# Layer 0's first projection moved into the startup plan, with the ctx-half modulation reworked

A Trainium2 kernel in Tile, reviewed for correctness before it was run.

## The reference

~~~python
import math
import jax
import jax.numpy as jnp
from jax import lax
import numpy as np
D_MODEL = 1024
BATCH = 1
SEQ = 256
DEPTH = 2
GRID_W = 64
CTX_LEN = 256
HEAD_DIM = 64
N_HEADS = D_MODEL // 128
N_KV_HEADS = N_HEADS // 4
GQA_GROUP = N_HEADS // N_KV_HEADS
ATTN_WIDTH = N_HEADS * HEAD_DIM
KV_WIDTH = N_KV_HEADS * HEAD_DIM
WINDOW = 128
BLOCK = 128
ROPE_THETA = 10000.0
HYENA_ORDER = 2
HYENA_WIDTH = D_MODEL // 4
SHORT_CONV = 3
FILTER_BANDS = 16
FILTER_EMB = 2 * FILTER_BANDS + 1
FILTER_HIDDEN = 64
DECAY_TARGET = 1e-2
FAST_DECAY_PCT = 0.3
SLOW_DECAY_PCT = 1.5
FNET_WIDTH = D_MODEL // 4
FNET_GROUPS = 4
FNET_GROUP_DIM = FNET_WIDTH // FNET_GROUPS
N_BRANCHES = 3
Q_END = ATTN_WIDTH
K_END = Q_END + KV_WIDTH
V_END = K_END + KV_WIDTH
HY_END = V_END + (HYENA_ORDER + 1) * HYENA_WIDTH
FN_END = HY_END + FNET_WIDTH
IN_WIDTH = FN_END + N_BRANCHES * D_MODEL
D_FF = 256 * ((8 * D_MODEL // 3 + 255) // 256)
N_EXPERTS = 8
TOP_K = 2
EPS = 1e-6
kernel_name = "hybrid_dit_swa_hyena_fnet_moe"
def rms_norm(x, g):
    xf = x.astype(jnp.float32)
    y = xf * lax.rsqrt(jnp.mean(jnp.square(xf), axis=-1, keepdims=True) + EPS)
    return (y * g.astype(jnp.float32)).astype(x.dtype)
def modulate(x, g, shift, scale):
    return rms_norm(x, g) * (1 + scale[:, None, :]) + shift[:, None, :]
def adaln(cond, w, b, i):
    lo, hi = 3 * i * D_MODEL, 3 * (i + 1) * D_MODEL
    mod = jax.nn.silu(cond) @ w[:, lo:hi] + b[lo:hi]
    return jnp.split(mod, 3, axis=-1)
def axial_rope_tables(L):
    rows = L // GRID_W
    r, col = jnp.meshgrid(jnp.arange(rows), jnp.arange(GRID_W), indexing="ij")
    pos = jnp.stack([r.reshape(-1), col.reshape(-1)], axis=-1).astype(jnp.float32)
    n_freq = HEAD_DIM // 4
    inv = ROPE_THETA ** (-jnp.arange(n_freq, dtype=jnp.float32) / n_freq)
    ang = pos[:, :, None] * inv
    return jnp.cos(ang), jnp.sin(ang)
def apply_axial_rope(x, cos, sin):
    B, L, H, _ = x.shape
    xf = x.astype(jnp.float32).reshape(B, L, H, 2, 2, HEAD_DIM // 4)
    x1, x2 = xf[..., 0, :], xf[..., 1, :]
    c, s = cos[None, :, None], sin[None, :, None]
    out = jnp.stack([x1 * c - x2 * s, x1 * s + x2 * c], axis=-2)
    return out.reshape(B, L, H, HEAD_DIM).astype(x.dtype)
def q_heads(pr, q_gain):
    B, L, _ = pr.shape
    return rms_norm(pr[..., :Q_END].reshape(B, L, N_HEADS, HEAD_DIM), q_gain)
def kv_heads(pr_kv, k_gain):
    B, L, _ = pr_kv.shape
    k = rms_norm(pr_kv[..., :KV_WIDTH].reshape(B, L, N_KV_HEADS, HEAD_DIM), k_gain)
    v = pr_kv[..., KV_WIDTH:].reshape(B, L, N_KV_HEADS, HEAD_DIM)
    return k, v
def softmax_with_sink(s, sink):
    m = jnp.maximum(jnp.max(s, axis=-1, keepdims=True), sink)
    p = jnp.exp(s - m)
    return p / (jnp.sum(p, axis=-1, keepdims=True) + jnp.exp(sink - m))
def latent_window_attention(q, k, v, k_ctx, v_ctx, sink):
    B, L, _, _ = q.shape
    nb = L // BLOCK
    qb = q.reshape(B, nb, BLOCK, N_KV_HEADS, GQA_GROUP, HEAD_DIM)
    def band(t):
        tp = jnp.pad(t, ((0, 0), (BLOCK, BLOCK), (0, 0), (0, 0)))
        tp = tp.reshape(B, nb + 2, BLOCK, N_KV_HEADS, HEAD_DIM)
        return jnp.concatenate([tp[:, :-2], tp[:, 1:-1], tp[:, 2:]], axis=2)
    kb, vb = band(k), band(v)
    scale = HEAD_DIM ** -0.5
    s_loc = jnp.einsum("bnqhgd,bnjhd->bnhgqj", qb, kb,
                       preferred_element_type=jnp.float32) * scale
    qpos = jnp.arange(nb)[:, None, None] * BLOCK + jnp.arange(BLOCK)[None, :, None]
    kpos = (jnp.arange(nb)[:, None, None] - 1) * BLOCK + jnp.arange(3 * BLOCK)[None, None, :]
    mask = (jnp.abs(qpos - kpos) <= WINDOW) & (kpos >= 0) & (kpos < L)
    s_loc = jnp.where(mask[None, :, None, None], s_loc, -jnp.inf)
    s_ctx = jnp.einsum("bnqhgd,bjhd->bnhgqj", qb, k_ctx,
                       preferred_element_type=jnp.float32) * scale
    s = jnp.concatenate([s_loc, s_ctx], axis=-1)
    sk = sink.astype(jnp.float32).reshape(N_KV_HEADS, GQA_GROUP)[None, None, :, :, None, None]
    p = softmax_with_sink(s, sk).astype(v.dtype)
    n_loc = 3 * BLOCK
    o = (jnp.einsum("bnhgqj,bnjhd->bnqhgd", p[..., :n_loc], vb)
         + jnp.einsum("bnhgqj,bjhd->bnqhgd", p[..., n_loc:], v_ctx))
    return o.reshape(B, L, ATTN_WIDTH)
def context_attention(q, k, v, sink):
    B, C, _, _ = q.shape
    qg = q.reshape(B, C, N_KV_HEADS, GQA_GROUP, HEAD_DIM)
    s = jnp.einsum("bqhgd,bjhd->bhgqj", qg, k,
                   preferred_element_type=jnp.float32) * HEAD_DIM ** -0.5
    sk = sink.astype(jnp.float32).reshape(N_KV_HEADS, GQA_GROUP)[None, :, :, None, None]
    p = softmax_with_sink(s, sk).astype(v.dtype)
    o = jnp.einsum("bhgqj,bjhd->bqhgd", p, v)
    return o.reshape(B, C, ATTN_WIDTH)
def hyena_filter_spectrum(L, w1, b1, fr1, w2, b2, fr2, w3):
    f32 = jnp.float32
    t = jnp.linspace(0.0, 1.0, L, dtype=f32)[:, None]
    w = 2.0 * math.pi * jnp.arange(L, dtype=f32)[:, None] / L
    fb = jnp.linspace(1e-4, FILTER_BANDS - 1, FILTER_BANDS, dtype=f32)
    z = jnp.concatenate([t, jnp.cos(fb * w), -jnp.sin(fb * w)], axis=-1)
    h = jnp.sin(fr1.astype(f32) * (z @ w1.astype(f32) + b1.astype(f32)))
    h = jnp.sin(fr2.astype(f32) * (h @ w2.astype(f32) + b2.astype(f32)))
    h = (h @ w3.astype(f32)).reshape(L, 2, HYENA_ORDER, HYENA_WIDTH)
    deltas = jnp.abs(jnp.linspace(math.log(DECAY_TARGET) / SLOW_DECAY_PCT,
                                  math.log(DECAY_TARGET) / FAST_DECAY_PCT,
                                  HYENA_WIDTH, dtype=f32))
    h = h * jnp.exp(-t * deltas)[:, None, None, :]
    k = jnp.concatenate([h[:, 0], jnp.zeros_like(h[:1, 0]), h[:0:-1, 1]], axis=0)
    k = k / jnp.sum(jnp.abs(k), axis=0, keepdims=True)
    return jnp.fft.rfft(k, axis=0)
def hyena_mixer(u, conv_w, conv_b, k_spec, bias):
    L = u.shape[1]
    uc = lax.conv_general_dilated(u, conv_w, window_strides=(1,),
                                  padding=((SHORT_CONV // 2, SHORT_CONV // 2),),
                                  dimension_numbers=("NWC", "WIO", "NWC"),
                                  feature_group_count=u.shape[-1]) + conv_b
    *gates, z = jnp.split(uc.astype(jnp.float32), HYENA_ORDER + 1, axis=-1)
    for o, gate in enumerate(gates):
        zc = jnp.fft.irfft(jnp.fft.rfft(z, n=2 * L, axis=1) * k_spec[None, :, o],
                           n=2 * L, axis=1)[:, :L]
        z = gate * (zc + bias[o].astype(jnp.float32) * z)
    return z.astype(u.dtype)
def fnet_mixer(u):
    B, L, _ = u.shape
    ug = u.astype(jnp.float32).reshape(B, L, FNET_GROUPS, FNET_GROUP_DIM).transpose(0, 2, 1, 3)
    y = jnp.fft.fft2(ug, norm="ortho").real
    return y.transpose(0, 2, 1, 3).reshape(B, L, FNET_WIDTH).astype(u.dtype)
def merge_branches(pr, attn_o, hy_o, fn_o, w_pa, w_ph, w_pf, w_o):
    B, L, _ = pr.shape
    g = jax.nn.sigmoid(pr[..., FN_END:].reshape(B, L, N_BRANCHES, D_MODEL))
    m = (g[:, :, 0] * (attn_o @ w_pa) + g[:, :, 1] * (hy_o @ w_ph) + g[:, :, 2] * (fn_o @ w_pf))
    return m @ w_o
def swiglu(h, wg, wu, wd):
    return (jax.nn.silu(h @ wg) * (h @ wu)) @ wd
def moe_swiglu(h, w_router, wg, wu, wd):
    logits = jnp.einsum("bld,de->ble", h, w_router).astype(jnp.float32)
    top_val, top_idx = lax.top_k(logits, TOP_K)
    top_w = jax.nn.softmax(top_val, axis=-1)
    combine = jnp.einsum("blk,blke->ble", top_w,
                         jax.nn.one_hot(top_idx, N_EXPERTS, dtype=jnp.float32)).astype(h.dtype)
    out = jnp.zeros_like(h)
    for e in range(N_EXPERTS):
        out = out + combine[..., e:e + 1] * swiglu(h, wg[e], wu[e], wd[e])
    return out
def setup_inputs(seed: int = 0) -> dict:
    key = jax.random.key(seed)
    ks = iter(jax.random.split(key, 40))
    def nrm(shape, scale=1.0):
        return jax.random.normal(next(ks), shape, jnp.float32) * scale
    D, W, E, F = D_MODEL, HYENA_WIDTH, N_EXPERTS, D_FF
    n_dense, n_moe = (DEPTH + 1) // 2, DEPTH // 2
    return {
        "x": nrm((BATCH, SEQ, D)),
        "c": nrm((BATCH, D)),
        "ctx": nrm((BATCH, CTX_LEN, D)),
        "c_ctx": nrm((D,)),
        "w_ada": nrm((DEPTH, D, 6 * D), 0.5 * D ** -0.5),
        "b_ada": nrm((DEPTH, 6 * D), 0.01),
        "norm1_g": 1.0 + nrm((DEPTH, D), 0.02),
        "norm2_g": 1.0 + nrm((DEPTH, D), 0.02),
        "w_in": nrm((DEPTH, D, IN_WIDTH), D ** -0.5),
        "q_norm_g": 1.0 + nrm((DEPTH, HEAD_DIM), 0.02),
        "k_norm_g": 1.0 + nrm((DEPTH, HEAD_DIM), 0.02),
        "attn_sink": nrm((DEPTH, N_HEADS), 0.5),
        "hy_conv_w": nrm((DEPTH, SHORT_CONV, 1, (HYENA_ORDER + 1) * W), SHORT_CONV ** -0.5),
        "hy_conv_b": nrm((DEPTH, (HYENA_ORDER + 1) * W), 0.02),
        "hy_filt_w1": nrm((DEPTH, FILTER_EMB, FILTER_HIDDEN), FILTER_EMB ** -0.5),
        "hy_filt_b1": nrm((DEPTH, FILTER_HIDDEN), 0.1),
        "hy_filt_freq1": 1.0 + nrm((DEPTH, FILTER_HIDDEN), 0.02),
        "hy_filt_w2": nrm((DEPTH, FILTER_HIDDEN, FILTER_HIDDEN), FILTER_HIDDEN ** -0.5),
        "hy_filt_b2": nrm((DEPTH, FILTER_HIDDEN), 0.1),
        "hy_filt_freq2": 1.0 + nrm((DEPTH, FILTER_HIDDEN), 0.02),
        "hy_filt_w3": nrm((DEPTH, FILTER_HIDDEN, 2 * HYENA_ORDER * W), FILTER_HIDDEN ** -0.5),
        "hy_bias": nrm((DEPTH, HYENA_ORDER, W)),
        "w_proj_attn": nrm((DEPTH, ATTN_WIDTH, D), ATTN_WIDTH ** -0.5),
        "w_proj_hyena": nrm((DEPTH, W, D), W ** -0.5),
        "w_proj_fnet": nrm((DEPTH, FNET_WIDTH, D), FNET_WIDTH ** -0.5),
        "w_out": nrm((DEPTH, D, D), D ** -0.5),
        "ffn_w_gate": nrm((n_dense, D, F), D ** -0.5),
        "ffn_w_up": nrm((n_dense, D, F), D ** -0.5),
        "ffn_w_down": nrm((n_dense, F, D), F ** -0.5),
        "moe_router": nrm((n_moe, D, E), D ** -0.5),
        "moe_w_gate": nrm((n_moe, E, D, F), D ** -0.5),
        "moe_w_up": nrm((n_moe, E, D, F), D ** -0.5),
        "moe_w_down": nrm((n_moe, E, F, D), F ** -0.5),
    }
def reference(x, c, ctx, c_ctx, w_ada, b_ada, norm1_g, norm2_g, w_in, q_norm_g, k_norm_g,
              attn_sink, hy_conv_w, hy_conv_b, hy_filt_w1, hy_filt_b1, hy_filt_freq1,
              hy_filt_w2, hy_filt_b2, hy_filt_freq2, hy_filt_w3, hy_bias, w_proj_attn,
              w_proj_hyena, w_proj_fnet, w_out, ffn_w_gate, ffn_w_up, ffn_w_down,
              moe_router, moe_w_gate, moe_w_up, moe_w_down):
    L = x.shape[1]
    C = ctx.shape[1]
    cos, sin = axial_rope_tables(L)
    cond_ctx = c_ctx[None, :]
    for l in range(DEPTH):
        last = l == DEPTH - 1
        filt = (hy_filt_w1[l], hy_filt_b1[l], hy_filt_freq1[l], hy_filt_w2[l], hy_filt_b2[l],
                hy_filt_freq2[l], hy_filt_w3[l])
        proj = (w_proj_attn[l], w_proj_hyena[l], w_proj_fnet[l], w_out[l])
        sh, sc, gt = adaln(c, w_ada[l], b_ada[l], 0)
        sh_c, sc_c, gt_c = adaln(cond_ctx, w_ada[l], b_ada[l], 0)
        h = modulate(x, norm1_g[l], sh, sc)
        h_c = modulate(ctx, norm1_g[l], sh_c, sc_c)
        pr = h @ w_in[l]
        q = apply_axial_rope(q_heads(pr, q_norm_g[l]), cos, sin)
        k, v = kv_heads(pr[..., Q_END:V_END], k_norm_g[l])
        k = apply_axial_rope(k, cos, sin)
        if last:
            k_c, v_c = kv_heads(h_c @ w_in[l][:, Q_END:V_END], k_norm_g[l])
        else:
            pr_c = h_c @ w_in[l]
            q_c = q_heads(pr_c, q_norm_g[l])
            k_c, v_c = kv_heads(pr_c[..., Q_END:V_END], k_norm_g[l])
        attn_o = latent_window_attention(q, k, v, k_c, v_c, attn_sink[l])
        hy_o = hyena_mixer(pr[..., V_END:HY_END], hy_conv_w[l], hy_conv_b[l],
                           hyena_filter_spectrum(L, *filt), hy_bias[l])
        fn_o = fnet_mixer(pr[..., HY_END:FN_END])
        y = merge_branches(pr, attn_o, hy_o, fn_o, *proj)
        x = x + gt[:, None, :] * y
        if not last:
            attn_c = context_attention(q_c, k_c, v_c, attn_sink[l])
            hy_c = hyena_mixer(pr_c[..., V_END:HY_END], hy_conv_w[l], hy_conv_b[l],
                               hyena_filter_spectrum(C, *filt), hy_bias[l])
            fn_c = fnet_mixer(pr_c[..., HY_END:FN_END])
            ctx = ctx + gt_c[:, None, :] * merge_branches(pr_c, attn_c, hy_c, fn_c, *proj)
        sh2, sc2, gt2 = adaln(c, w_ada[l], b_ada[l], 1)
        if l % 2 == 0:
            i = l // 2
            ffn = functools_partial_dense = (lambda t, i=i: swiglu(t, ffn_w_gate[i], ffn_w_up[i], ffn_w_down[i]))
        else:
            i = l // 2
            ffn = (lambda t, i=i: moe_swiglu(t, moe_router[i], moe_w_gate[i], moe_w_up[i],
                                            moe_w_down[i]))
        x = x + gt2[:, None, :] * ffn(modulate(x, norm2_g[l], sh2, sc2))
        if not last:
            sh2_c, sc2_c, gt2_c = adaln(cond_ctx, w_ada[l], b_ada[l], 1)
            ctx = ctx + gt2_c[:, None, :] * ffn(modulate(ctx, norm2_g[l], sh2_c, sc2_c))
    return x
_drawn_inputs = setup_inputs
def setup_inputs(seed=0):
    import zlib
    import numpy as np
    out = dict(_drawn_inputs(seed))
    spreads = {}
    factors = {'ctx': 3.394,
     'norm1_g': 4.817,
     'norm2_g': 15.837,
     'q_norm_g': 25.96,
     'k_norm_g': 25.989,
     'attn_sink': 8.0,
     'hy_conv_b': 4.686,
     'hy_filt_b1': 4.455,
     'hy_filt_freq1': 8.0,
     'hy_filt_b2': 4.534,
     'hy_filt_freq2': 8.0}
    for name, (base, spread) in spreads.items():
        noise = np.random.default_rng([zlib.crc32(name.encode()), seed]).standard_normal(out[name].shape)
        drawn = base * np.exp(spread * noise) if base else spread * noise
        out[name] = jnp.asarray(drawn.astype(out[name].dtype))
    for name, factor in factors.items():
        out[name] = (out[name] * factor).astype(out[name].dtype)
    return out
~~~

## The kernel before

This version passed the check below.

Parts that the change does not touch are left out, as marked.

~~~python
import math
from contextlib import ExitStack, contextmanager
import numpy as np
import concourse.bass as bass
import concourse.tile as tile
from concourse import mybir
F32 = mybir.dt.float32
F32R = mybir.dt.float32r
BF16 = mybir.dt.bfloat16
I32 = mybir.dt.int32
AF = mybir.ActivationFunctionType
OP = mybir.AluOpType
AX = mybir.AxisListType
D = 1024
KD = D // 128
L = 256
NH, NKV, HD = 8, 2, 64
HW = 256
E = 8
FF = 2816
NFG = FF // 256
NFK = FF // 128
EPS = 1e-6
TWO_PI = 2.0 * math.pi
MAGIC = 12582912.0
C1 = 6.28125
C2 = float(np.float32(np.round((TWO_PI - C1) * 2.0 ** 21) / 2.0 ** 21))
C3 = float(np.float32(TWO_PI - C1 - C2))
PI_LO = 3.1415925
NEG = -1e30
CAP = 128
NW = 34
SHIFT = 16
NZ = 24
XEARLY = 10
NKEPT = 8
EVERY = 2, 2
XRAW = 9
XHL = 1
AHEAD = 10
PLAN = "xxxxxxxxcwwlllfglllllcc", "nnnmnnnnnmta01nta", "nfnn0a1a0ga1a0a1a0a", "ahh00hh1hh1011h01h1"
IDC, LTC, ONE_C, IOC = 0, 128, 256, 384
class Run:
    def __init__(self, b, parts):
        self.b, self.parts = b, parts
        self.items, self.chains = [], []
        self.before = None
        self.count = 0
        self.live = 0
        self.last = None
    def item(self, chunks, mms, evac, same=False):
        if same:
            ch = self.last
        else:
            ch = [dict(src=c, get=None, users=0) for c in chunks]
        for c in ch:
            c["users"] += 1
        self.last = ch
        self.items.append((ch, mms, evac))
    def keep(self, src):
        c = dict(src=src, get=None, users=1)
        self.items.append(([c], [], lambda ps: self.b.ready.append(c["get"])))
    def tick(self):
        if self.before:
            self.before()
        self.count += 1
        for c in list(self.chains):
            if next(c, self) is self:
                self.chains.remove(c)
    def load(self, c):
        c["get"] = self.b.chunk(*c["src"])
        self.live += 1
    def ahead(self):
        for ch, _, _ in self.items:
            for c in ch:
                if c["get"] is None:
                    if self.live >= 3:
                        return
                    self.load(c)
    def go(self):
        self.ahead()
        while self.items:
# ... lines 83 to 86 left out
            ps = self.b.mm() if mms else None
            for i, mm in enumerate(mms):
                mm(ps, [c["get"] for c in ch])
                if i < len(mms) - 1 and self.parts > 1:
# ... lines 91 to 100 left out
class Builder:
# ... lines 102 to 104 left out
    def pool(self, name, bufs=1, **kw):
        return self.es.enter_context(self.tc.tile_pool(name=name, bufs=bufs, **kw))
    def W(self, dt=F32, name="w", shift=0):
        return self.work.tile([128, 512 + 4 * SHIFT], dt, name=name, tag="w")[:, shift:shift + 512]
    def WS(self, dt=F32):
        return self.W(dt, shift=SHIFT)
    def X(self, dt=F32):
        return self.xp.tile([128, 512], dt, name="x", tag="x", bufs=8)
# ... lines 113 to 123 left out
    def Z(self, dt=F32):
        return self.acts.tile([128, 512], dt, name="z", tag="z") if self.acts else self.V(dt)
    def mm(self):
        return self.psum.tile([128, 512], F32, name="mm", tag="mm", bufs=3)
    def ax(self):
        return self.psum.tile([128, 512], F32, name="ax", tag="ax", bufs=4)
    def copy(self, out, in_):
        self.nc.scalar.activation(out, in_, AF.Copy)
    def split(self, src, hi, lo, scale=None):
        if scale is None:
            self.nc.scalar.activation(hi, src, AF.Copy)
            self.nc.vector.tensor_tensor(lo, src, hi.bitcast(F32), OP.subtract)
        else:
            self.nc.scalar.activation(hi, src, AF.Copy, scale=scale)
            self.nc.vector.scalar_tensor_tensor(lo, src, scale, hi.bitcast(F32), OP.mult, OP.subtract)
    def halves(self, t, n, scale=None, new=None):
        new = new or self.V
        hi, lo = new(F32R), new(F32R)
        self.split(t[:, :n], hi[:, :n], lo[:, :n], scale)
        return hi, lo
    def mm3(self, out, lhs, rhs, start, stop):
# ... lines 145 to 159 left out
    def prefetch(self, x):
        def step():
            raw = self.early.tile([128, 1024], F32, name="raw", tag="raw", bufs=XEARLY)
# ... lines 163 to 165 left out
    def raw(self):
        return self.stream.tile([128, 1024], F32, name="raw", tag="raw", bufs=4)
    def next(self, src, nk):
        return self.ready.pop(0) if self.ready else self.chunk(src, nk)
    def chunk(self, src, nk, cols=512):
# ... lines 171 to 174 left out
        else:
            raw = rp.tile([128, 1024], F32, name="raw", tag="raw", bufs=nraw)
# ... lines 177 to 179 left out
        hi = pool.tile([128, 1024], F32R, name="whi", tag="whi", bufs=nhl)
        lo = pool.tile([128, 1024], F32R, name="wlo", tag="wlo", bufs=nhl)
# ... lines 182 to 188 left out
    def constants(self):
        nc, a = self.nc, self.a
        cp = self.cp
        self.ct = cp.tile([128, KD, 2], F32, name="cT")
        nc.sync.dma_start(self.ct, a["cT"])
        self.fsc = cp.tile([128, 4], F32, name="fsc")
# ... lines 195 to 197 left out
        self.cst = cp.tile([128, 512], F32, name="cst")
# ... lines 199 to 202 left out
        self.mhalf = cp.tile([128, 8], F32, name="mhalf")
        nc.vector.memset(self.mhalf, -0.5)
        self.cs = cp.tile([128, KD, 32], F32, name="cs")
        nc.vector.memset(self.cs, 0.0)
        nc.scalar.activation(self.cs[:, :, 0:2], self.ct, AF.Silu)
        self.acc = cp.tile([128, 512], F32, name="acc")
        self.mod = [cp.tile([128, 2, 48], F32, name=f"mod{l}") for l in range(2)]
        self.A = [[cp.tile([128, 2, KD], F32, name=f"A{l}{i}") for i in range(2)] for l in range(2)]
        self.vec = cp.tile([128, 2, 40], F32, name="vec")
        self.bada = cp.tile([128, 2, 48], F32, name="bada")
    def constants2(self):
# ... lines 214 to 216 left out
        self.identr = cp.tile([128, 128], F32R, name="identr")
        self.copy(self.identr, self.ident)
        self.pick = cp.tile([128, 2, 32], F32, name="pick")
# ... lines 220 to 222 left out
        self.identb = cp.tile([128, 128], BF16, name="identb")
        self.copy(self.identb, self.ident)
        t = self.W()
        self.gqk = t[:, 0:256].rearrange("p (l i d) -> p l i d", l=2, i=2)
        for i, n in enumerate(("q_norm_g", "k_norm_g")):
            dma(self.gqk[:, :, i, :], a[n].rearrange("(o l) h -> o l h", o=1).to_broadcast([128, 2, HD]))
        self.rope = t[:, 256:512].rearrange("p (t i d) -> p t i d", t=2, i=2)
# ... lines 230 to 232 left out
        self.maskb = cp.tile([128, 2, 128], BF16, name="maskb")
        self.copy(self.maskb, mk[:, :256].rearrange("p (t k) -> p t k", t=2))
        self.sink = cp.tile([128, 2, NH], F32, name="sink")
        dma(self.sink, a["attn_sink"].rearrange("(o l) h -> o l h", o=1).to_broadcast([128, 2, NH]))
        self.ltrib, self.onesb = (cp.tile([128, 128], BF16, name=f"tri{i}") for i in range(2))
        self.copy(self.ltrib, self.ltri)
        self.copy(self.onesb, self.ones)
        self.low8 = cp.tile([128, 8, 8], F32, name="low8")
        dma(self.low8, a["low8"])
        self.wr = cp.tile([128, KD, E], F32, name="wr")
        dma(self.wr, a["router"])
    def ada_load(self, k):
        if k < 6:
            t = self.adap.tile([128, 2048], F32, name="w_mod", tag="w_mod", bufs=6)
# ... lines 247 to 259 left out
    def ada_steps(self, l, g, wide=False):
        nc = self.nc
        st = {}
        def step(k, xs):
            if k == 0 and xs[0] == 0:
                st["ps"] = self.psum.tile([128, 512], F32, name="ad", tag="ad", bufs=1)
# ... lines 266 to 291 left out
    def ada_rows(self, l, g, nv):
# ... lines 293 to 300 left out
        def add(k, x):
            for i, r in enumerate(st["raw"].pop((k, x))):
                j = 2 * x + i
                for v in range(nv):
                    c = self.cs[:, k, v:v + 1]
                    if k == 0:
                        st["acc"][v][j] = self.W()
                        nc.scalar.activation(st["acc"][v][j], r, AF.Copy, scale=c)
                    else:
                        a = st["acc"][v][j]
                        nc.vector.scalar_tensor_tensor(a, r, c, a, OP.mult, OP.add)
        def total():
            ps = self.psum.tile([128, 512], F32, name="ad", tag="ad", bufs=1)
# ... lines 314 to 354 left out
    def rsqrt(self, v, n):
        nc = self.nc
        nc.gpsimd.tensor_tensor(v[:, :n], v[:, :n], self.mhalf[:, :n], OP.pow)
        return v[:, :n]
    def new_h(self, new=None):
        new = new or self.V
        self.h = ([new(F32R) for _ in range(KD)], [new(F32R) for _ in range(KD)])
# ... lines 362 to 364 left out
    def rstd_steps(self, half, out):
        nc = self.nc
        c0 = 256 * half
        def first():
# ... lines 369 to 372 left out
            v = self.small.tile([128, 8], F32, name="var", tag="var", bufs=2)
            nc.vector.tensor_scalar(v[:, :2], ps[:, :2], 1.0 / D, EPS, OP.mult, OP.add)
            out.append(self.rsqrt(v, 2))
        def second():
            y = out.pop()
            out.append(self.ax())
            for j in range(2):
                nc.tensor.transpose(out[0][:, j * 128:(j + 1) * 128], y[:, j:j + 1].to_broadcast([128, 128]), self.ident)
        return [first, second]
    def hslices(self, half):
        h = self.hctx if half else self.h
        o = 0 if self.packed else 256 * half
        return [(h[0][k][:, o:o + 256], h[1][k][:, o:o + 256]) for k in range(KD)]
    def prenorm(self):
        nc = self.nc
        for k in range(KD):
            sq = self.W() if k else self.acc
            nc.scalar.activation(sq, self.x0[k], AF.Square)
            if k:
                nc.gpsimd.tensor_tensor(self.acc, self.acc, sq, OP.add)
            yield
        ps = self.ax()
        for j in range(4):
            nc.tensor.matmul(ps[:, j:j + 1], self.acc[:, j * 128:(j + 1) * 128], self.ones[:, 0:1], start=True, stop=True)
        v = self.small.tile([128, 8], F32, name="var", tag="var", bufs=2)
        nc.vector.tensor_scalar(v[:, :4], ps[:, :4], 1.0 / D, EPS, OP.mult, OP.add)
        y = self.rsqrt(v, 4)
        yield
        bc = self.ax()
        for j in range(4):
            nc.tensor.transpose(bc[:, j * 128:(j + 1) * 128], y[:, j:j + 1].to_broadcast([128, 128]), self.ident)
        yield
        self.xr = [self.W() for _ in range(KD)]
        for k in range(KD):
            nc.vector.tensor_tensor(self.xr[k], self.x0[k], bc, OP.mult)
            if k % 4 == 3:
                yield
    def modulate(self, l, i, half, k, f):
        nc = self.nc
        hi, lo = self.hslices(half)[k]
        sh = 0 if i == 0 else 24
        A, b = self.A[l][i][:, half, k:k + 1], self.mod[l][:, half, sh + k:sh + k + 1]
        nc.scalar.activation(hi, f, AF.Identity, bias=b, scale=A)
        nc.vector.tensor_scalar(f, f, A, b, OP.mult, OP.add)
        return lo, f, hi.bitcast(F32), OP.subtract
    def scaled(self, l, i, half, k):
        t = self.V()[:, :256]
        self.nc.scalar.activation(t, self.xT[k][half], AF.Copy, scale=self.A[l][i][:, half, k:k + 1])
        self.xs[half][k] = t
    def norm_steps(self, l, i, half):
        nc = self.nc
        out, late = [], []
        sh = 0 if i == 0 else 24
        def tile(k):
            t = self.xs[half][k]
            nc.vector.tensor_tensor(t, t, out[0][:, :256], OP.mult)
            hi, lo = self.hslices(half)[k]
            b = self.mod[l][:, half, sh + k:sh + k + 1]
            nc.scalar.activation(hi, t, AF.Identity, bias=b)
            late.append((lo, t, b, hi.bitcast(F32), OP.add, OP.subtract))
            while len(late) > (k < KD - 1):
                nc.vector.scalar_tensor_tensor(*late.pop(0))
        return self.rstd_steps(half, out) + [lambda k=k: tile(k) for k in range(KD)]
    def htok(self, k, j):
        h = self.h
        if self.packed and j > 1:
            h, j = self.hctx, j - 2
        return h[0][k][:, 128 * j:128 * j + 128], h[1][k][:, 128 * j:128 * j + 128]
    def group_K(self, chunks, rhs, cols, evac, pool, ntile=4, hooks={}):
        ps = [pool() for _ in range(ntile)]
        tot = sum(c[1] for c in chunks)
        k0 = 0
        for ci, (src, nk) in enumerate(chunks):
            get = self.next(src, nk)
            last = ci == len(chunks) - 1
            if ci in hooks:
                hooks[ci]()
            order = [(t, k) for t in range(ntile) for k in range(nk)] if last else \
                [(t, k) for k in range(nk) for t in range(ntile)]
            for t, k in order:
                kk = k0 + k
                self.mm3(ps[t][:, :cols], get(k, t * 128, t * 128 + 128), rhs(kk), start=(kk == 0), stop=(kk == tot - 1))
                if kk == tot - 1:
                    evac(t, ps[t])
            k0 += nk
    def tile_T(self, src, rhs, cols, evac, pool):
# ... lines 459 to 488 left out
    def order(self, ins, after):
        if after is not None:
            self.tc.add_manual_dep(ins.ins, after.ins.name, mybir.DependencyInfo(
                mybir.DependencyClass.NoSync, mybir.DependencyReason.DATA), reason="order")
    @contextmanager
    def in_order(self, only=None):
# ... lines 495 to 498 left out
        for i in bb.instructions[n:]:
# ... lines 500 to 502 left out
            if e is not None:
                self.tc.add_manual_dep(i, e.name, mybir.DependencyInfo(
# ... lines 505 to 537 left out
    def big(self, dt):
        return self.bigp.tile([128, 2048], dt, name="big", tag="big", bufs=2)
    def mid(self, dt=F32R):
        return self.bigp.tile([128, 1024], dt, name="mid", tag="mid", bufs=2)
# ... lines 542 to 573 left out
    def spectrum(self, l, Fm, F2, tabs):
# ... lines 575 to 588 left out
        def sums(tt):
            for op, lst in ((OP.add, S), (OP.subtract, Df)):
                r = self.W()
                nc.vector.tensor_tensor(r, *raw[tt], op)
                lst[tt] = r, self.W(F32R)
                self.copy(lst[tt][1], r)
        def rests(tt):
            for lst in (S, Df):
                r, hi = lst[tt]
                lo = self.W(F32R)
                nc.vector.tensor_tensor(lo, r, hi.bitcast(F32), OP.subtract)
                lst[tt] = hi, lo
        for f, tt in ((decay, 0), (sums, 0), (decay, 1), (rests, 0), (sums, 1), (rests, 1)):
# ... lines 602 to 610 left out
        v = self.small.tile([128, 8], F32, name="var", tag="var", bufs=2)
# ... lines 612 to 618 left out
        yield
        late = None
        for i, (fc, src, wb) in enumerate(((0, S, 1), (128, S, 1), (-1, Df, 0), (384, Df, 0), (-2, S, 1))):
            po = self.ax()
            for tt in range(2):
                f = Fm(tt, fc) if fc >= 0 else F2(256 * tt - 128 * (fc + 1), 256 * tt - 128 * fc)
                self.mm3(po, f, src[tt], start=(tt == 0), stop=(tt == 1))
            def evac(i=i, po=po, wb=wb):
                tabs.append(self.W(name="tab"))
                nc.vector.tensor_tensor(tabs[i], po, rinv, OP.mult)
                if wb:
                    nc.gpsimd.tensor_tensor(tabs[i], tabs[i], self.bias[l], OP.add)
                if l == 1:
                    nc.gpsimd.dma_start(self.tabd[i], tabs[i])
            if late:
                late()
            late = evac
            yield
        late()
        yield
    def short_conv(self, l, m, ps, S):
        nc = self.nc
        pad = self.work.tile([128, 520], F32, name="pad", tag="pad", bufs=2)
# ... lines 642 to 648 left out
        w = [v[:, 16 + 3 * m + j:17 + 3 * m + j] for j in range(3)]
        nc.scalar.activation(o3, p3[:, :, 0:256], AF.Identity, bias=v[:, 34 + m:35 + m], scale=w[0])
        nc.vector.scalar_tensor_tensor(o3, p3[:, :, 1:257], w[1], o3, OP.mult, OP.add)
        nc.vector.scalar_tensor_tensor(o3, p3[:, :, 2:258], w[2], o3, OP.mult, OP.add)
# ... lines 653 to 664 left out
    def long_conv(self, z, tabs, o, S, Fm):
        nc = self.nc
        n = 256 * S
        Y = [None] * 4
# ... lines 669 to 679 left out
        def times(p, ps):
            ta, tbm, td = (0, 2, 4) if p == 0 else (1, 3, 1)
            zr, zi = v3(ps[0]), v3(ps[1])
            out = []
            for q, a, b, op in ((0, ta, tbm, OP.subtract), (1, tbm, td, OP.add)):
                t, u = self.V(), self.V()
                nc.vector.tensor_tensor(v3(t), zr, tb(a), OP.mult)
# ... lines 687 to 690 left out
        def finish(p, ts):
            for q, t in enumerate(ts):
                Y[2 * q + p] = self.halves(t, n)
        p0 = forward(0)
# ... lines 695 to 717 left out
    def hyena(self, l, gts, z, S, Fm, IF, tabs, out):
# ... lines 719 to 736 left out
        Y = yield from self.long_conv(zr, tabs, 0, S, Fm)
# ... lines 738 to 744 left out
        Y = yield from self.long_conv(z1, tabs, 1, S, Fm)
# ... lines 746 to 756 left out
    def fnet(self, u, S, CB, CL, out):
        hi, lo = [[self.Z(F32R) for _ in range(2)] for _ in range(2)]
        last = None
        for i in range(S):
# ... lines 761 to 771 left out
            V = []
# ... lines 773 to 793 left out
    def rope_tables(self, l):
        nc = self.nc
        T = self.W().rearrange("p (q t i d) -> p q t i d", q=2, t=2, i=2)
        G = self.small.tile([128, 2, HD], F32, name="gsc", tag="gsc", bufs=1)
# ... lines 798 to 809 left out
    def head_norm(self, q):
# ... lines 811 to 813 left out
        ss = self.small.tile([128, 8], F32, name="ss", tag="ss", bufs=4)
# ... lines 815 to 830 left out
    def queries(self, g, j0, q, tabs, QT):
        nc = self.nc
        T, G = tabs
# ... lines 834 to 860 left out
    def keys(self, kall, tabs, KT):
        nc = self.nc
        T, G = tabs
# ... lines 864 to 891 left out
    def attend(self, l, j, g, hp, kts, QT, KT, VV, oT):
# ... lines 893 to 896 left out
        st = self.small.tile([128, 5, 2], F32, name="st", tag="st", bufs=8)
# ... lines 898 to 911 left out
        P = []
# ... lines 913 to 916 left out
        for h in range(2):
            p = self.W()
            nc.scalar.activation(p[:, :n], sc[h][:, :n], AF.Exp, bias=ng[:, h:h + 1],
                                 accum_out=sm[:, h:h + 1])
            P.append(p)
# ... lines 922 to 924 left out
        nc.vector.reciprocal(rd, sm)
        nc.scalar.activation(P[0][:, :n], P[0][:, :n], AF.Copy, scale=rd[:, 0:1])
        nc.vector.tensor_scalar(P[1][:, :n], P[1][:, :n], rd[:, 1:2], None, OP.mult)
        yield
# ... lines 929 to 959 left out
        yield
        nc.gpsimd.tensor_tensor(lo, t, hi.bitcast(F32), OP.subtract)
        yield
    def first(self, l, hooks={}):
        n = 512 if l == 0 else 256
        hh, hl = self.h
        u, z = [], [None, None]
        def ev(t, ps):
            if t < 2:
                u.append(self.halves(ps, n))
            else:
                z[t - 2] = self.short_conv(l, 4 + t - 2, ps, n // 256)
        self.group_K([(self.a["w_in0"][l, x], 2) for x in range(4)], lambda k: (hh[k][:, :n], hl[k][:, :n]), n, ev, self.any,
                     hooks=hooks)
        self.uz = u, z
    def mixers(self, l):
        nc, a, tc = self.nc, self.a, self.tc
        S = 2 if l == 0 else 1
        n = 256 * S
        hh, hl = self.h
        def rhs(c):
            return lambda k: (hh[k][:, :c], hl[k][:, :c])
        if l == 0:
            IF_ = self.load_split("IF", 1024, nc.gpsimd, True)
            CB, CL = (self.load_split(x, w, nc.gpsimd, new=self.X) for x, w in (("CB", 256), ("CL", 1024)))
        else:
            IF_, CB, CL = self.consts
# ... lines 987 to 1009 left out
        def tile(src, evac):
            def mm(ps, get, ks):
                for k in ks:
                    self.mm3(ps[:, :n], get[0](k, 0, 128), (hh[k][:, :n], hl[k][:, :n]), start=(k == 0), stop=(k == 7))
            run.item([(src, KD, 128)], [lambda ps, get: mm(ps, get, range(4)), lambda ps, get: mm(ps, get, range(4, 8))], evac)
        def gtile(t):
# ... lines 1016 to 1026 left out
        QT = [[None] * nq for _ in range(2)]
        KT = [[t[:, 0:512], t[:, 512:1024]] for t in (self.mid() for _ in range(2))]
        VV = [self.W(F32R) for _ in range(2)]
# ... lines 1030 to 1047 left out
        G = {}
        M = [None] * KD
# ... lines 1050 to 1052 left out
        def gate(t, b):
            def ev(ps):
                G[t, b] = room.pop() if room and b == 1 else self.V()
                self.last_tanh = nc.scalar.activation(gf(G[t, b]), ps[:, :n], AF.Tanh, scale=0.5)
            tile(a["w_inT"][l, 4 + 3 * t + b], ev)
        br = []
# ... lines 1059 to 1089 left out
        if l == 0:
            run.before = lambda: self.fill(run.count % 2)
        run.go()
        run.before = None
        while run.chains:
# ... lines 1095 to 1111 left out
        for t in range(4):
            proj(4 + t, 1)
            gate(2 * t, 0)
            gate(2 * t + 1, 0)
        run.go()
        while run.chains or steps:
            run.tick()
# ... lines 1119 to 1122 left out
        for x in range(3):
            run.keep((a["w_out0"][l, x], 2))
        run.go()
        if l == 0:
            t = self.small.tile([128, 8], F32, name="var", tag="var", bufs=2)
# ... lines 1128 to 1137 left out
    def out0(self, m):
# ... lines 1139 to 1156 left out
        self.group_K([(a["w_out0"][0, x], 2) for x in range(4)], lambda k: m[k], 512, evo0, self.any,
                     hooks={3: lambda: self.gu0.extend(self.kept([a["ffn_gu0"][k] for k in range(4)], room))})
        self.new_h(self.WS)
        for x in range(2):
            get = self.chunk(a["ffn_gu0"][4 + 2 * x:6 + 2 * x].rearrange("k p c -> p k c"), 2)
# ... lines 1162 to 1188 left out
    def ffn_first(self, do):
        hh, hl = self.h
        self.act = []
        self.group_R(self.gu0, lambda k, c: (hh[k][:, c], hl[k][:, c]), 2, self.ffn_ev(self.act, 0),
                     {(0, 4): lambda: do(1), (0, 6): lambda: do(5), (1, 0): lambda: do(4)})
    def ffn(self):
        nc, a = self.nc, self.a
        hh, hl = self.h
        def rhs(k):
            return hh[k], hl[k]
        for f0, f1 in ((0, 6), (6, 11)):
            act = self.act if f0 == 0 else []
            for fg in range(max(f0, 1), f1):
                if fg == 7:
                    self.fm, IF_ = (self.load_split(x, 1024, nc.gpsimd, True) for x in ("Fm", "IF"))
                    t = self.W(F32R)
                    CB = self.load_split("CB", 256, nc.gpsimd, room=(t[:, :256], t[:, 256:]))
# ... lines 1206 to 1227 left out
            for gi in range(2):
# ... lines 1229 to 1232 left out
                self.fill(2)
        self.new_h()
        for src in srcs[NKEPT // 2:]:
            get = self.chunk(*src)
# ... lines 1237 to 1242 left out
        with self.in_order():
# ... lines 1244 to 1246 left out
            steps += self.norm_steps(1, 0, 1)
            self.first(1, {2: lambda: do(1), 3: lambda: (do(1), [self.scaled(1, 0, 1, d) for d in range(4, KD)])})
            do(8)
    def router_shift(self):
        nc = self.nc
        sh = self.mod[1][:, 0, 24:32]
        self.lg0 = self.cp.tile([128, E], F32, name="lg0")
# ... lines 1254 to 1257 left out
    def out1(self, m, extra):
        nc, a = self.nc, self.a
        sm = self.moe1
        self.hr = [[sm.tile([128, D], F32R, name=f"hr{tt}{y}") for y in range(2)] for tt in range(2)]
        lgp = self.psum.tile([128, 512], F32, name="ad", tag="ad", bufs=1)
        todo = {}
        rows = {}
        def update(d, ps):
# ... lines 1266 to 1274 left out
            if d != KD - 2:
                for e in (d - 1, d) if d == KD - 1 else (d,):
                    nc.scalar.activation(todo[e][1], self.xT[e][0], AF.Copy, scale=self.A[1][1][:, 0, e:e + 1])
        def sums(d):
            s = self.acc if d == KD - 3 else todo[d][0]
# ... lines 1280 to 1300 left out
        def load(n):
            while len(gets) < min(n, len(srcs)):
                if len(gets) == 8:
                    self.extra, self.last_dma = extra, self.dma
                gets.append(self.next(srcs[len(gets)], 2))
        for q in range(2):
            ps = [self.any() for _ in range(4)]
# ... lines 1308 to 1324 left out
        v = self.small.tile([128, 8], F32, name="var", tag="var", bufs=2)
        nc.vector.tensor_scalar(v[:, :2], ssq[:, 0:2], 1.0 / D, EPS, OP.mult, OP.add)
        y = self.rsqrt(v, 2)
        lg = sm.tile([128, 2, E], F32, name="lg")
        for tt in range(2):
            nc.vector.scalar_tensor_tensor(lg[:, tt, :], lgp[:, 8 * tt:8 * tt + 8], y[:, tt:tt + 1], self.lg0, OP.mult, OP.add)
        for q in range(2):
            for tt in range(2):
                nc.scalar.activation(self.hr[tt][0][:, 512 * q:512 * q + 512], rows[q, tt], AF.Copy, scale=y[:, tt:tt + 1])
        m0, m1 = (sm.tile([128, 2, E, E], F32, name=f"rk{i}") for i in range(2))
        a1 = lg[:, :, None, :].to_broadcast([128, 2, E, E])
# ... lines 1336 to 1340 left out
        rk = sm.tile([128, 2, E], F32, name="rk")
        nc.vector.reduce_sum(rk, m0, axis=AX.X)
        sel = sm.tile([128, 2, E], BF16, name="sel")
        nc.vector.tensor_scalar(sel, rk, 2.0, None, OP.is_lt)
        pp = self.any()
        self.cnt = sm.tile([128, 2], F32, name="cnt")
# ... lines 1347 to 1351 left out
        self.posm = sm.tile([128, 2, E], F32, name="posm")
# ... lines 1353 to 1355 left out
        for q in range(2):
            c = slice(512 * q, 512 * q + 512)
            for tt in range(2):
                hi, lo = self.hr[tt]
                nc.vector.scalar_tensor_tensor(lo[:, c], rows[q, tt], y[:, tt:tt + 1], hi[:, c].bitcast(F32),
                                               OP.mult, OP.subtract)
        nc.vector.reduce_max(self.cnt[:, 0:1], pp[:, 16:24], axis=AX.X)
        self.lg, self.rk = lg, rk
# ... lines 1364 to 1367 left out
    def onehot(self):
        return self.moe1.tile([128, 2, 2, 128], F32R, name="P", tag="P", bufs=1)
# ... lines 1370 to 1373 left out
    def weigh(self):
        nc, sm = self.nc, self.moe1
        self.comb = sm.tile([128, 2, 2, E], F32R, name="comb")
        f = sm.tile([128, 3, 2, E], F32, name="f01")
        v = sm.tile([128, 6, 2], F32, name="v01")
        for i in range(2):
            nc.vector.tensor_scalar(f[:, i], self.rk, float(i), None, OP.is_equal)
            nc.vector.tensor_tensor(f[:, 2], self.lg, f[:, i], OP.mult)
            nc.vector.reduce_sum(v[:, i, :], f[:, 2], axis=AX.X)
        nc.vector.tensor_tensor(v[:, 2, :], v[:, 1, :], v[:, 0, :], OP.subtract)
        self.order(nc.scalar.activation(v[:, 3, :], v[:, 2, :], AF.Exp), self.tail[0])
        nc.vector.tensor_scalar(v[:, 4, :], v[:, 3, :], 1.0, None, OP.add)
# ... lines 1386 to 1391 left out
        self.cnti = sm.tile([128, 1], I32, name="cnti")
        nc.vector.tensor_copy(self.cnti, self.cnt[:, 0:1])
    def slots(self, P, ne, then=None):
# ... lines 1395 to 1398 left out
        for d in range(KD):
            if d % 3 == 0:
                pss = [self.any() if then else self.ax() for _ in range(min(3, KD - d))]
                for y in range(2):
                    for i, ps in enumerate(pss):
                        for tt in range(2):
                            c = 128 * (d + i)
# ... lines 1406 to 1409 left out
            lo = self.moe1.tile([128, 256], F32R, name="xe", tag="xe", bufs=8)
            sh = self.mod[1][:, 0, 24 + d:25 + d]
            up = nc.scalar.activation(hi[:, :n], ps[:, :n], AF.Identity, bias=sh)
            self.tail = up, nc.vector.scalar_tensor_tensor(lo[:, :n], ps[:, :n], sh, hi[:, :n].bitcast(F32), OP.add, OP.subtract)
            xe[0].append(hi)
            xe[1].append(lo)
# ... lines 1416 to 1418 left out
    def scatter_side(self, P, comb):
        nc = self.nc
        PT = self.moe.tile([128, 256], F32R, name="PT", tag="PT", bufs=2)
        w = self.moe.tile([128, 1], F32, name="wsl", tag="wsl", bufs=2)
# ... lines 1423 to 1431 left out
    def expert(self, gu, dn, xe, off, PT, w, then=None, last=False):
        nc = self.nc
        aT = self.moe.tile([128, NFK, 2, 128], F32R, name="aT", tag="aT", bufs=1)
        for fg in range(NFG):
            ps = self.mm()
            for x in range(4):
                get = self.next(gu(fg, x), 2)
                for k in range(2):
                    kk = 2 * x + k
# ... lines 1441 to 1450 left out
        for gi in range(2):
# ... lines 1452 to 1459 left out
            hi = self.moe.tile([128, 512], F32R, name="ye", tag="ye", bufs=2)
            lo = self.moe.tile([128, 512], F32R, name="yel", tag="ye", bufs=2)
            nc.scalar.activation(hi, ps, AF.Copy, scale=w)
            nc.vector.scalar_tensor_tensor(lo, ps, w, hi.bitcast(F32), OP.mult, OP.subtract)
            for q in range(4):
                d = 4 * gi + q
                po = self.ax()
                for y, t in enumerate((hi, lo)):
                    nc.tensor.matmul(po[:, :256], t[:, 128 * q:128 * q + 128], PT,
                                     start=(y == 0), stop=(y == 1))
# ... lines 1470 to 1489 left out
    def overflow(self):
        nc, a, tc = self.nc, self.a, self.tc
        n = nc.values_load(self.cnti[0:1, 0:1], min_val=0, max_val=256)
        with tc.If(n > CAP):
            with tc.For_i(0, E, 1) as e:
                pe = self.moe.tile([128, 2], F32, name="pe", tag="pe", bufs=1)
                ce = self.moe.tile([128, 2, 2, 2], F32R, name="ce", tag="ce", bufs=1)
                t = self.onehot()
                P = [t[:, tt, 0, :] for tt in range(2)]
# ... lines 1499 to 1524 left out
    def main(self):
        nc, a, tc = self.nc, self.a, self.tc
        sbuf = lambda name, bufs=1, **kw: tc.tile_pool(name=name, bufs=bufs, **kw)
# ... lines 1528 to 1530 left out
        self.tabd = [dram.tile([128, 512], F32, name=f"tabd{i}") for i in range(5)]
# ... lines 1532 to 1540 left out
    def startup(self):
# ... lines 1542 to 1546 left out
            for k in range(KD):
                self.x0.append(self.X())
                dma(self.x0[-1], a["xT"][:, k, :])
                yield
        def load_ada():
            for k in range(KD):
                self.ada_load(k)
                yield
        def load_taps():
            self.w3 = [self.W(), self.W()]
            for d in range(2):
                dma(self.w3[d], a["filt_w3"][:, 512 * d:512 * d + 512])
            yield
            self.dec = self.W()
            dma(self.dec, a["decay"])
            yield
        def load_small():
            dma(self.cst, a["cst"])
            yield
            dma(self.vec, a["vec"])
            dma(self.bada, a["b_ada"])
            yield
            self.bias = [self.W(), self.W()]
            for l in range(2):
                self.dma = dma(self.bias[l], a["hy_bias"][l:l + 1, :].to_broadcast([128, 512]))
            yield
        def ada():
            steps = self.ada_steps(0, 0, True)
            for f in steps:
                f()
                yield
        def taps():
            self.hps = [[[], []] for _ in range(2)]
            for tt in range(2):
                self.taps(tt)
                yield
        def matrix(steps):
            for f in steps:
                f()
                yield
        def modulated():
            self.new_h(self.Z)
            late = None
            for k in range(KD):
                for half in range(2):
                    new = self.modulate(0, 0, half, k, self.xr[k][:, 256 * half:256 * half + 256])
                    if late:
                        nc.vector.tensor_tensor(*late)
                    late = new
                if k == KD - 1:
                    nc.vector.tensor_tensor(*late)
                yield
        ff, self.fm = self.load_steps("Fm", 1024, nc.sync, True)
        fg, F2 = self.load_steps("F2", 512, nc.sync)
        fm = lambda tt, c: self.fm(512 * tt + c, 512 * tt + c + 128)
        self.tabs = [[], self.tabd]
        run = {"m": self.filter_mlp(), "x": load_x(), "l": load_ada(), "w": load_taps(), "c": load_small(), "a": ada(),
               "t": taps(), "f": matrix(ff), "g": matrix(fg), "n": self.prenorm(), "h": modulated(),
               "0": self.spectrum(0, fm, F2, self.tabs[0]), "1": self.spectrum(1, fm, F2, [])}
        for c in "".join(PLAN[:3]):
            next(run[c])
        self.last_dma = self.dma
        yield
        for c in PLAN[3]:
            next(run[c])
        self.constants2()
        self.rest = run["0"], run["1"]
    def layers(self, sbuf):
        nc, a = self.nc, self.a
        with sbuf("work", NW, side="right") as self.work:
            with self.in_order():
                steps = self.startup()
                with sbuf("adap") as self.adap:
                    next(steps)
                acts = sbuf("acts", NZ)
                self.acts = acts.__enter__()
                for _ in steps:
                    pass
            self.layer0()
            acts.__exit__(None, None, None)
            self.acts = None
            self.early = self.pool("early")
            self.filler = [self.prefetch(x) for x in range(XEARLY)]
            return self.mixers(1)
    def ada_fill(self):
        parts = [self.ada_rows(1, g, 2 if g == 0 else 1) for g in range(3)]
        loads = [f for p in parts for f in p[0]]
        steps = []
        for g, (_, adds, ends) in enumerate(parts):
            n = 1 if g == 0 else 2
            for i in range(0, len(adds), n):
                steps.append(adds[i:i + n])
            steps += [[f] for f in ends]
        todo, out = list(loads), []
        def run(fs):
            for f in fs:
                f()
        ahead = [todo.pop(0), todo.pop(0)]
        for fs in steps:
            more = [todo.pop(0) for _ in fs if todo and fs[0] not in sum((p[2] for p in parts), [])]
            out.append(lambda fs=fs, more=more: run(more + fs))
        out.insert(0, lambda: run(ahead))
        return out
    def layer0(self):
        self.filler = self.ada_steps(0, 1) + self.ada_steps(0, 2)
        self.first(0)
        self.out0(self.mixers(0))
        self.filler = self.ada_fill()
        self.ffn()
def _tables():
    f = np.float32
    cst = np.zeros((128, 512), f)
    cst[:, 0:128] = np.eye(128)
    cst[:, 128:256] = np.triu(np.ones((128, 128)), 1)
    cst[:, 256:384] = 1.0
    cst[:, 384:512] = np.arange(128)[None, :]
    i, j = np.arange(128)[:, None], np.arange(128)[None, :]
    mask = np.zeros((128, 2, 128), f)
    mask[:, 0, :] = np.where(j > i, NEG, 0.0)
    mask[:, 1, :] = np.where(j < i, NEG, 0.0)
    low8 = np.broadcast_to(np.tril(np.ones((8, 8), f), -1)[None], (128, 8, 8)).copy()
    t = np.arange(L)
    pos = np.stack([t // 64, t % 64], -1).astype(f)
    inv = (f(10000.0) ** (-np.arange(16, dtype=f) / f(16))).astype(f)
    ang = (pos[:, :, None] * inv).astype(f).astype(np.float64)
    co, si = np.cos(ang), np.sin(ang)
    rope = np.zeros((L, 2, 2, 2, 16))
    rope[:, 0] = co[:, :, None, :]
    rope[:, 1, :, 0] = -si
    rope[:, 1, :, 1] = si
    rope = rope.reshape(2, 128, 2, 64).transpose(1, 0, 2, 3).astype(f)
    n2 = 2 * L
    ph = 2 * np.pi * ((t[:, None] * t[None, :]) % n2) / n2
    c, s = np.cos(ph), -np.sin(ph)
    ny = np.where(t % 2 == 0, 1.0, -1.0)
    F = np.zeros((L, 6, 128))
    F[:, 0], F[:, 1] = c[:, :128], c[:, 128:]
    F[:, 2], F[:, 3] = s[:, :128], s[:, 128:]
    F[:, 4], F[:, 5] = s[:, :128], c[:, :128]
    F[:, 2, 0] = ny
    F[:, 4, 0] = 0.0
    F[:, 5, 0] = ny
    F = F.reshape(2, 128, 768).transpose(1, 0, 2).astype(f)
    Fm = F[:, :, :512].reshape(128, 1024)
    F2 = F[:, :, 512:].reshape(128, 512)
    IFm = np.zeros((4, 128, L))
    IFm[0], IFm[1] = c.T[:128] * 2 / n2, c.T[128:] * 2 / n2
# ... lines 1694 to 1699 left out
    CB = np.zeros((128, 2, 128))
# ... lines 1701 to 1703 left out
    CB = CB.reshape(128, 256).astype(f)
    pl = 2 * np.pi * ((t[:, None] * t[None, :]) % L) / L
    CL = np.stack([np.cos(pl), -np.sin(pl)], 1) / 128.0
    CL = CL.reshape(2, 128, 512).transpose(1, 0, 2).reshape(128, 1024).astype(f)
# ... lines 1708 to 1727 left out
def host(inp):
# ... lines 1729 to 1746 left out
    for l in range(2):
        s = slice(64 * l, 64 * l + 64)
        filt[0:33, s] = inp["hy_filt_w1"][l]
        filt[s, 128 + 64 * l:192 + 64 * l] = inp["hy_filt_w2"][l]
        for i, n in enumerate(("hy_filt_b1", "hy_filt_freq1", "hy_filt_b2", "hy_filt_freq2")):
            fv[s, i] = inp[n][l]
    filt[0:33, 256:512] = zt
# ... lines 1754 to 1783 left out
def kernel(**inputs):
# ... lines 1785 to 1788 left out
    a = {n: nc.dram_tensor(n, v.shape, mybir.dt.from_np(v.dtype), kind="ExternalInput").ap() for n, v in arrays.items()}
    a["out"] = nc.dram_tensor("out", (128, 8, 256), F32, kind="ExternalOutput").ap()
# ... lines 1791 to 1796 left out
~~~

## The change

The change overlaps layer 0's first input projection with the tail of startup. `self.first(0, ...)` now runs inside the ordered startup region. Its per-chunk hooks emit the modulation steps and some spectrum steps two k-tiles at a time, so TensorE can start before all eight h tiles exist. The ctx half of `modulate` moves its scaling from VectorE to ScalarE and folds the bias into the residual, and the deferred residual becomes a closure. Spectrum steps no longer run in startup stay in `self.rest`.

~~~diff
--- before.py
+++ after.py
@@ -37,9 +37,9 @@
 EVERY = 2, 2
 XRAW = 9
 XHL = 1
 AHEAD = 10
-PLAN = "xxxxxxxxcwwlllfglllllcc", "nnnmnnnnnmta01nta", "nfnn0a1a0ga1a0a1a0a", "ahh00hh1hh1011h01h1"
+PLAN = "xxxxxxxxcwwlllfglllllcc", "nnnmnnnnnmta01nta", "nfnn0a1a0ga1a0a1a0a", "a", ("hh", "hh00", "hh10", "hh11")
 IDC, LTC, ONE_C, IOC = 0, 128, 256, 384
 class Run:
     def __init__(self, b, parts):
         self.b, self.parts = b, parts
@@ -411,11 +411,15 @@
         nc = self.nc
         hi, lo = self.hslices(half)[k]
         sh = 0 if i == 0 else 24
         A, b = self.A[l][i][:, half, k:k + 1], self.mod[l][:, half, sh + k:sh + k + 1]
+        if half:
+            nc.scalar.activation(f, f, AF.Copy, scale=A)
+            nc.scalar.activation(hi, f, AF.Identity, bias=b)
+            return lambda: nc.vector.scalar_tensor_tensor(lo, f, b, hi.bitcast(F32), OP.add, OP.subtract)
         nc.scalar.activation(hi, f, AF.Identity, bias=b, scale=A)
         nc.vector.tensor_scalar(f, f, A, b, OP.mult, OP.add)
-        return lo, f, hi.bitcast(F32), OP.subtract
+        return lambda: nc.vector.tensor_tensor(lo, f, hi.bitcast(F32), OP.subtract)
     def scaled(self, l, i, half, k):
         t = self.V()[:, :256]
         self.nc.scalar.activation(t, self.xT[k][half], AF.Copy, scale=self.A[l][i][:, half, k:k + 1])
         self.xs[half][k] = t
@@ -1584,18 +1588,17 @@
             for f in steps:
                 f()
                 yield
         def modulated():
-            self.new_h(self.Z)
             late = None
             for k in range(KD):
                 for half in range(2):
                     new = self.modulate(0, 0, half, k, self.xr[k][:, 256 * half:256 * half + 256])
                     if late:
-                        nc.vector.tensor_tensor(*late)
+                        late()
                     late = new
                 if k == KD - 1:
-                    nc.vector.tensor_tensor(*late)
+                    late()
                 yield
         ff, self.fm = self.load_steps("Fm", 1024, nc.sync, True)
         fg, F2 = self.load_steps("F2", 512, nc.sync)
         fm = lambda tt, c: self.fm(512 * tt + c, 512 * tt + c + 128)
@@ -1606,10 +1609,14 @@
         for c in "".join(PLAN[:3]):
             next(run[c])
         self.last_dma = self.dma
         yield
-        for c in PLAN[3]:
-            next(run[c])
+        def go(plan):
+            for c in plan:
+                next(run[c])
+        go(PLAN[3])
+        self.new_h(self.Z)
+        self.first(0, {i: lambda p=p: go(p) for i, p in enumerate(PLAN[4])})
         self.constants2()
         self.rest = run["0"], run["1"]
     def layers(self, sbuf):
         nc, a = self.nc, self.a
@@ -1648,9 +1655,8 @@
         out.insert(0, lambda: run(ahead))
         return out
     def layer0(self):
         self.filler = self.ada_steps(0, 1) + self.ada_steps(0, 2)
-        self.first(0)
         self.out0(self.mixers(0))
         self.filler = self.ada_fill()
         self.ffn()
 def _tables():
~~~

## The check

The check is the build for the chip, then a run in the instruction-level simulator with its race detector on. The run must end, and the outputs must be finite and agree with the reference within bounds. The ways it can end:

A. it passes
B. a data race: two accesses to the same memory (SBUF, PSUM or DRAM) that nothing orders, a PSUM bank conflict among them
C. a semaphore race: a wait that different increments can meet, or an increment or clear that is not ordered with a wait and can change what the wait sees
D. deadlock or hang: instructions wait on each other for ever, whether the build finds the cycle, the simulator stops, or the run times out
E. NaN or inf turns up in an output or on the way
F. wrong values: finite, but they differ from the reference by more than the check allows
G. a read of memory that was never written or still holds another tile's data, or an access out of bounds
H. the build refuses the kernel: no space, an operand or instruction that the hardware rules do not allow, or a check of the builder such as low-precision accumulation
I. the chip stops the program with an error

## The review, before the run

**Least trusted place: h tiles against the projection's matmuls.** `group_K` fetches chunk `ci`, runs `hooks[ci]()`, then emits matmuls for `kk = 2*ci, 2*ci+1`. The hooks are `"hh"`, `"hh00"`, `"hh10"`, `"hh11"`, so each advances `modulated()` by two steps. No earlier plan string contains `h`, so hook 0 makes its first two steps.

The generator is pipelined by one residual. It calls `modulate`, then `late()` for the previous half, then sets `late = new`. Only `if k == KD - 1` flushes the residual before the `yield`. Hook 0 emits:
- k=0, half 0: hi written, nothing pending before it.
- k=0, half 1: hi written, lo(0,0) emitted.
- k=1, half 0: hi written, lo(0,1) emitted.
- k=1, half 1: hi written, lo(1,0) emitted. lo(1,1) stays in `late`.

Control then returns to `group_K`, which emits the kk=1 matmuls. In `first`, `n = 512` for l=0 and rhs is `(hh[k][:, :n], hl[k][:, :n])`. The lo operand therefore covers `hl[1][:, 0:512]`, but only columns 0:256 have a writer in program order. `hslices` puts half 1 at `256 * half`, the missing columns. lo(1,1) is emitted only by hook 1, after these reads.

Tile derives dependencies from code order. It sees this as a write after a read, so it makes the late write wait for the matmul. `in_order` cannot repair it. The same gap recurs at k=3 and k=5; only k=7 is flushed. The old plan finished all eight `h` steps before `first(0)`, so deferral was harmless.

**What those bytes hold.** `hl[1]` is a `Z` tile in `acts`, opened after `adap` closed. `adap` is 6 × 2048 × 4 = 48 KiB per partition, and `acts` is 24 × 512 × 4 = 48 KiB. The pool very likely lies where the `w_mod` tiles were. The read then meets an earlier tile's bytes, which the simulator refuses. If the bytes were never written, they are NaN.

**ctx arithmetic.** `f*A`, then `hi = f + b` and `lo = (f + b) - hi`, is the form `scaled` and `norm_steps` already use. The in-place ScalarE write and the later VectorE read are visible to Tile. The closures bind per-call locals, and `lambda p=p` binds correctly. Safe.

**new_h placement.** It runs before `first` captures `hh, hl = self.h` and before the first `h` step. Sixteen Z tiles fit in 24. Safe.

**xr lifetime.** All eight `xr` W tiles have their last use in hook 3, before the four `halves` and two `short_conv` results, except t=0, whose evacuation also follows hook 3. Work pressure should not grow there.

**PSUM.** Four `self.any()` tiles stay open across the hooks while spectrum steps take `ax()`. If `any` gave all four ax banks, the ordered PE stream could deadlock. `first(1, ...)` already runs `norm_steps`, which take `ax()`, inside such hooks, so a free ax slot is plausible. The body of `any` is not shown, so some doubt remains.

**Spectrum counts.** Before the last phase, `0` has advanced 5 and `1` has advanced 4. The old plan ended at 9 and 10; the new one ends at 8 and 7. The remainder stays in `self.rest`. Its consumer is not shown; tables arriving late would be a secondary risk.

**Accumulation.** Each ps[t] opens at kk=0 and closes at kk=7 in its own tile. Hook matmuls go to other tiles. Safe.

**Races and semaphores.** No manual semaphores are touched, and Tile orders the overlapping accesses it sees. The fault is in the order it was given.

Chances: A 6%, B 3%, C 1%, D 9%, E 7%, F 4%, G 66%, H 4%, I 0%.

Forecast: G.

## The result

The version read memory that it had not written, or went out of bounds.

~~~text
RuntimeError: Attempt to read data for sbuf tensor z_384 (id: 110) accessed memory that's potentially conflicting with
  - w_mod_132 (line 246, 
~~~

## The repair

A later version passed the same check. Against the failing version:

~~~diff
--- before.py
+++ after.py
@@ -1590,20 +1590,21 @@
                 yield
         def modulated():
             late = None
             for k in range(KD):
                 for half in range(2):
                     new = self.modulate(0, 0, half, k, self.xr[k][:, 256 * half:256 * half + 256])
                     if late:
                         late()
                     late = new
-                if k == KD - 1:
+                if k % 2:
                     late()
+                    late = None
                 yield
         ff, self.fm = self.load_steps("Fm", 1024, nc.sync, True)
         fg, F2 = self.load_steps("F2", 512, nc.sync)
         fm = lambda tt, c: self.fm(512 * tt + c, 512 * tt + c + 128)
         self.tabs = [[], self.tabd]
         run = {"m": self.filter_mlp(), "x": load_x(), "l": load_ada(), "w": load_taps(), "c": load_small(), "a": ada(),
                "t": taps(), "f": matrix(ff), "g": matrix(fg), "n": self.prenorm(), "h": modulated(),
                "0": self.spectrum(0, fm, F2, self.tabs[0]), "1": self.spectrum(1, fm, F2, [])}
         for c in "".join(PLAN[:3]):
~~~

## Why

The fault is a mismatch between how far `modulated()` runs per hook and how far its deferred residual lags. `group_K` runs `hooks[ci]()` and then emits the matmuls of that chunk, here `kk = 2*ci` and `kk = 2*ci + 1`. Each entry of `PLAN[4]` begins with `"hh"`, so each hook advances `modulated()` by two values of k.

Within those steps the residual of one half is emitted only when the next half is modulated. The failing version flushes the last one only under `if k == KD - 1`.

Hook 0 therefore emits, in this order:
- k=0, half 0: hi.
- k=0, half 1: hi, then the residual of (0, 0).
- k=1, half 0: hi, then the residual of (0, 1).
- k=1, half 1: hi, then the residual of (1, 0).

The residual of (1, 1) is still held in `late` when the hook returns. Next come the matmuls of kk=0, then those of kk=1. In `first`, n is 512 for layer 0, and the right-hand side is `(hh[k][:, :n], hl[k][:, :n])`, so the low operand spans `hl[1][:, 0:512]`. `hslices` places half 1 at `256 * half`, so columns 256 to 511 have no earlier writer. Their writer is emitted by hook 1, after the read in code order. The same gap occurs at k=3 and k=5; only k=7 is flushed.

Tile takes dependencies from code order, so it sees a write that must follow the read.

The bytes read belong to an older tile. `new_h(self.Z)` takes the h tiles from `acts`, which is opened after the `adap` block closes. `adap` holds 6 × 2048 × 4 bytes, which is 48 KiB per partition, and `acts` holds 24 × 512 × 4 bytes, also 48 KiB. The tool's message agrees: a read of `z_384` "accessed memory that's potentially conflicting with" `w_mod_132`. Both names match the tiles made in `Z` and in `ada_load`.

The repair replaces `if k == KD - 1:` with `if k % 2:`. The residual of each odd k's second half is now emitted before the `yield`, and so before the hook returns. Every hook ends after an odd k, and 7 is odd, so the last k is covered too. Between an even k and the next k the residual still lags, but both lie in one hook.

The added `late = None` accompanies that flush. Without it, the next even k would call the same closure again. That call would rewrite the same low half from the same `f`, `b` and `hi`, as redundant work after the matmul had read it (not run).

This is a cure: the writer now stands before the reader in code order, and the check passes. The repair leaves the rest of the change as it was: the new ctx arithmetic in `modulate`, the place of `new_h`, the hooks, and the spectrum steps moved to `self.rest`. Since that version passes, none of them is a second fault under this check.

The message is cut short. It does not show which k or which columns were read, nor how far `z_384` and `w_mod_132` overlap. The body of `mm3` is left out above. The identification with k=1, half 1 comes from counting in code order and from the repair.

## On a chip

Yes, by the code: the matmuls for k=1, 3 and 5 would take leftover bytes, `w_mod` data at least in the tile the message names, as the low part of h in the ctx columns, and the residual written afterwards could not correct sums already formed. The likely result is finite but wrong layer 0 ctx projections. This rests on the code and the tool message; nothing shown runs it on a chip.

## The review in hindsight

The review named the fault and chose the right letter. The deciding step was to list what hook 0 emits and stop at the sentence "lo(1,1) stays in `late`", then to set that against the full 512-column slice that `first` passes for layer 0. Comparing the bytes of `adap` and `acts` then made a read of an older tile's bytes likelier than a read of bytes never written, and the message confirmed it by naming `w_mod_132`.

Its remaining doubts, free `ax` slots during the hooks and the smaller spectrum counts, are closed by the repaired version, which keeps both and passes.

One real flaw is the paragraph on `xr` lifetime. It says that all eight tiles have their last use in hook 3, where by the lines shown that holds only for `xr[5]`, `xr[6]` and `xr[7]`, the last use of `xr[0]` being in hook 0, and its "except t=0" clause is not an exception at all, since every evacuation follows hook 3. The conclusion did not depend on it.

## What to carry to other kernels

When a producer that lags by one step is cut into pieces interleaved with its consumer, list what is still pending at each cut and compare it with the full slice the consumer reads next. Here a flush only at the end of the loop was enough while the whole loop ran before the first read, and stopped being enough when the loop was cut. Tile orders accesses as the code gives them, so a write emitted after its reader is made to wait for that reader. When a pool opens after another has closed, an early read can meet the older pool's bytes.
